# A change to a kernel

A Trainium2 kernel in Tile. Each change is traced through the code before it is run; then its result is given, and at the end why.

## The inputs

From the reference program:

~~~python
D_MODEL = 1024
BATCH = 1
SEQ = 1024
DEPTH = 2
DEC_BATCH = 8
DEC_SEQ = 1
PAST_LEN = 1024
PAGE_SIZE = 128
N_A_LAYERS = DEPTH // 2
N_B_LAYERS = DEPTH - N_A_LAYERS
CONV_WIDTH = 3
HEAD_DIM = 64
N_HEADS = D_MODEL // HEAD_DIM
N_KV_HEADS = N_HEADS // 4
GROUP = N_HEADS // N_KV_HEADS
WINDOW = 128
D_FF = -(-8 * D_MODEL // (3 * 256)) * 256
ROPE_THETA = 10000.0
EPS = 1e-6
kernel_name = "yoco_shortconv_swa_sink_decoder_step"
_drawn_inputs = setup_inputs
def setup_inputs(seed: int = 0) -> dict:
    key = jax.random.key(seed)
    ks = jax.random.split(key, 24)
    f32 = jnp.float32
    D = D_MODEL
    def nrm(k, shape, scale):
        return jax.random.normal(k, shape, f32) * scale
    def gain(k, shape):
        return 1.0 + 0.05 * jax.random.normal(k, shape, f32)
    return {
        "x_prompt": nrm(ks[0], (BATCH, SEQ, D), 1.0),
        "x_sample": nrm(ks[1], (DEC_BATCH, DEC_SEQ, D), 1.0),
        "cache_conv": nrm(ks[2], (N_A_LAYERS, DEC_BATCH, CONV_WIDTH - 1, D), 1.0),
        "cache_k": nrm(ks[3], (DEC_BATCH, WINDOW, N_KV_HEADS, HEAD_DIM), 1.0),
        "cache_v": nrm(ks[4], (DEC_BATCH, WINDOW, N_KV_HEADS, HEAD_DIM), 1.0),
        "norm_a": gain(ks[5], (N_A_LAYERS, D)),
        "w_in_a": nrm(ks[6], (N_A_LAYERS, D, 3 * D), D ** -0.5),
        "conv_w": nrm(ks[7], (N_A_LAYERS, CONV_WIDTH, D), CONV_WIDTH ** -0.5),
        "w_out_a": nrm(ks[8], (N_A_LAYERS, D, D), D ** -0.5),
        "norm_kv": gain(ks[9], (D,)),
        "w_kv": nrm(ks[10], (D, 2 * N_KV_HEADS * HEAD_DIM), D ** -0.5),
        "norm_b": gain(ks[11], (N_B_LAYERS, D)),
        "w_q": nrm(ks[12], (N_B_LAYERS, D, N_HEADS * HEAD_DIM), D ** -0.5),
        "w_o": nrm(ks[13], (N_B_LAYERS, N_HEADS * HEAD_DIM, D), (N_HEADS * HEAD_DIM) ** -0.5),
        "sinks": nrm(ks[14], (N_B_LAYERS, N_HEADS), 0.5),
        "norm_ffn": gain(ks[15], (DEPTH, D)),
        "w_gu": nrm(ks[16], (DEPTH, D, 2 * D_FF), D ** -0.5),
        "w_down": nrm(ks[17], (DEPTH, D_FF, D), D_FF ** -0.5),
        "norm_final": gain(ks[18], (D,)),
    }
def setup_inputs(seed=0):
    import zlib
    import numpy as np
    out = dict(_drawn_inputs(seed))
    spreads = {}
    factors = {'norm_b': 8.0, 'sinks': 30.143}
    for name, (base, spread) in spreads.items():
        noise = np.random.default_rng([zlib.crc32(name.encode()), seed]).standard_normal(out[name].shape)
        drawn = base * np.exp(spread * noise) if base else spread * noise
        out[name] = __import__('jax').numpy.asarray(drawn.astype(out[name].dtype))
    for name, factor in factors.items():
        out[name] = (out[name] * factor).astype(out[name].dtype)
    return out
~~~

## The kernel

This version passes the check below. Parts that the changes do not touch are left out, as marked.

~~~python
from contextlib import ExitStack
from functools import partial
import numpy as np
import concourse.bass as bass
import concourse.tile as tile
from concourse import mybir
from concourse._compat import with_exitstack
F32 = mybir.dt.float32
F32R = mybir.dt.float32r
I32 = mybir.dt.int32
AF = mybir.ActivationFunctionType
ALU = mybir.AluOpType
AX = mybir.AxisListType
P = 128
D = 1024
NC = D // P
SEQ = 1024
NS = 8
T = SEQ + NS
DFF = 2816
NJ = DFF // P
W = 128
NKV = 4
HD = 64
EPS = 1e-6
MAGIC = 1597463007.0
NEG = -3.0e38
TT = [(0, 384), (384, 768), (768, T)]
CONV_ROUNDS = [(0, 4), (4, 8)]
FFN_ROUNDS = [(0, 5), (5, 10), (10, 15), (15, 18), (18, 22)]
S_GAIN = 0
S_CONVW = 48
S_SINK = 72
S_SROW = 88
S_NEG = 89
S_N = 90
C_ID, C_ONE, C_MU, C_MC, C_MP = range(5)
@with_exitstack
def trunk_kernel(ctx, tc, A):
    nc = tc.nc
    V, S, G, PE, Q = nc.vector, nc.scalar, nc.gpsimd, nc.tensor, nc.sync
    const = ctx.enter_context(tc.tile_pool(name="const", bufs=1))
    nt = ctx.enter_context(tc.tile_pool(name="nt", bufs=2))
    wp = ctx.enter_context(tc.tile_pool(name="wp", bufs=3))
    dr = ctx.enter_context(tc.tile_pool(name="dr", bufs=1, space=bass.MemoryType.DRAM))
    x = const.tile([P, NC, T], F32, name="x")
    Hh = const.tile([P, NC, T], F32R, name="Hh")
    Hl = const.tile([P, NC, T], F32R, name="Hl")
    cst = const.tile([P, 5, P], F32, name="cst")
    sm = const.tile([P, S_N], F32, name="sm")
    inv = const.tile([P, T], F32, name="inv")
    inv_tok = const.tile([P, len(TT), 4], F32, name="inv_tok")
# ... lines 53 to 55 left out
    def bc(ap, n):
        return ap[:, None, :].broadcast_to([P, n, P])
    def gain(i, k):
        return sm[:, S_GAIN + i * NC + k : S_GAIN + i * NC + k + 1]
    def fetch(src, n):
        raw = wp.tile([P, 1024], F32, name="wraw", bufs=3)
        Q.dma_start(raw[:, :n], src)
        return raw
    def load_w(src, n, lo=V, rows=None, raw=None, parts=1):
        raw = fetch(src, n) if raw is None else raw
        wh = wp.tile([P, 1024], F32R, name="wh", bufs=4)
        wl = wp.tile([P, 1024], F32R, name="wl", bufs=4)
        if rows is not None:
            gi, k0, nk = rows
            g = sm[:, S_GAIN + gi * NC + k0 : S_GAIN + gi * NC + k0 + nk]
            r3 = raw[:, :n].rearrange("p (k c) -> p k c", k=nk)
            G.tensor_tensor(
                r3, r3, g[:, :, None].broadcast_to([P, nk, n // nk]), op=ALU.mult
            )
        for i in range(parts):
            c = slice(i * n // parts, (i + 1) * n // parts)
            S.activation(wh[:, c], raw[:, c], AF.Copy)
            lo.tensor_tensor(wl[:, c], raw[:, c], wh[:, c].bitcast(F32), op=ALU.subtract)
        return wh, wl
    pools = []
    def mm_tile():
        return pools[-1].tile([P, 512], F32, name="mm")
    pending = []
    def later(groups, fn):
        if groups:
            pending.append([groups, fn])
        else:
            fn()
    def tick():
        for p in pending:
            p[0] -= 1
        while pending and pending[0][0] <= 0:
            pending.pop(0)[1]()
    def mm3(out, wh, wl, col0, xs, part=None):
        n = len(xs)
        for i in range(n) if part is None else part:
            xh, xl = xs[i]
            c = slice(col0 + i * P, col0 + (i + 1) * P)
            PE.matmul(out, wh[:, c], xh, start=i == 0, stop=False)
            PE.matmul(out, wh[:, c], xl, start=False, stop=False)
            PE.matmul(out, wl[:, c], xh, start=False, stop=i == n - 1)
        if i == n - 1:
            tick()
    def h_chunks(a, b):
        return [(Hh[:, k, a:b], Hl[:, k, a:b]) for k in range(NC)]
    def split(hi, lo, src, eng=V):
        S.activation(hi, src, AF.Copy)
        eng.tensor_tensor(lo, src, hi.bitcast(F32), op=ALU.subtract)
    def new_acc():
        return nt.tile([P, 384], F32, name="acc")
    def sq_acc(acc, k, a, b, eng=None):
        w = b - a
        xc = x[:, k, a:b]
        sq = acc if k == 0 else nt.tile([P, 384], F32, name="sq")
        if eng is None:
            S.activation(sq[:, :w], xc, AF.Square)
        else:
            eng.tensor_tensor(sq[:, :w], xc, xc, op=ALU.mult)
        if k:
            G.tensor_tensor(acc[:, :w], acc[:, :w], sq[:, :w], op=ALU.add)
    def token_blocks(ti):
        w = TT[ti][1] - TT[ti][0]
        nb = w // P
        at = [(t * P, t * P, P) for t in range(nb)]
        if w % P:
            at.append((w - P, nb * P, w % P))
        return at
    def rms_tokens(acc, ti):
        at = token_blocks(ti)
        n = len(at)
        ps = mm_tile()
        for t, (o, _, _) in enumerate(at):
            PE.matmul(ps[:, t : t + 1], acc[:, o : o + P], ones[:, 0:1], start=True, stop=True)
        st = nt.tile([P, 2, 4], F32, name="nst", bufs=1)
        v, z = st[:, 0, :n], st[:, 1, :n]
        y = inv_tok[:, ti, :n]
        V.tensor_scalar(v, ps[:, :n], 1.0 / D, EPS, op0=ALU.mult, op1=ALU.add)
        V.tensor_scalar(
            y.bitcast(I32), v.bitcast(I32), -0.5, MAGIC, op0=ALU.mult, op1=ALU.add
        )
        for _ in range(3):
            V.tensor_tensor(z, y, y, op=ALU.mult)
            V.scalar_tensor_tensor(z, z, -0.5, v, op0=ALU.mult, op1=ALU.mult)
            V.scalar_tensor_tensor(y, z, 1.5, y, op0=ALU.add, op1=ALU.mult)
        dg = nt.tile([P, 384], F32, name="dg", bufs=1)
        for t, (_, c, m) in enumerate(at):
            V.tensor_scalar(
                dg[:, c : c + m], ident[:, P - m :], y[:, t : t + 1], None, op0=ALU.mult
            )
        return dg
    def spread(dg, ti):
        w = TT[ti][1] - TT[ti][0]
        ib = mm_tile()
        PE.matmul(ib[:, :w], ones, dg[:, :w], start=True, stop=True)
        return ib[:, :w]
    def stats(acc, ti, first, second, then=None):
        a, b = TT[ti]
        def one():
            dg = rms_tokens(acc, ti)
            def two():
                S.activation(inv[:, a:b], spread(dg, ti), AF.Copy)
                if then is not None:
                    then()
            later(second - first, two)
        later(first, one)
    def prep(k, a, b, gi):
        hi, lo, xc = Hh[:, k, a:b], Hl[:, k, a:b], x[:, k, a:b]
        if gi is None:
            split(hi, lo, xc)
        else:
            S.activation(hi, xc, AF.Copy, scale=gain(gi, k))
            V.scalar_tensor_tensor(
                lo, xc, gain(gi, k), hi.bitcast(F32), op0=ALU.mult, op1=ALU.subtract
            )
    def x_add(ps, m, a, b):
        V.tensor_tensor(x[:, m, a:b], ps, x[:, m, a:b], op=ALU.add)
    def down_round(hid, w_dram, nk, gi=None, after_tile=None):
        per = 8 // nk
        n = per * nk * P
        def unit(u):
            k = min(per, NC - u * per) * nk * P
            return load_w(w_dram[:, u * n : u * n + k], k)
        def part(w, m, a, b):
            ps = mm_tile()
            mm3(
                ps[:, : b - a], *w, (m % per) * nk * P,
                [(h[:, a:b], l[:, a:b]) for h, l in hid],
            )
            x_add(ps[:, : b - a], m, a, b)
        if after_tile is None:
            for m in range(NC):
                if m % per == 0:
                    w = unit(m // per)
                for a, b in TT:
                    part(w, m, a, b)
            return
        units = [unit(u) for u in range(-(-NC // per))]
        for ti, (a, b) in enumerate(TT):
            acc = new_acc()
            for m in range(NC):
                part(units[m // per], m, a, b)
                sq_acc(acc, m, a, b)
                if gi != "final":
                    prep(m, a, b, gi)
            after_tile(acc, ti)
    def conv_mixer():
        with tc.tile_pool(name="cv", bufs=2) as cv:
            us = cv.tile([P, NC, NS], F32, name="us", bufs=1)
            upre = cv.tile([P, 2, NS], F32, name="upre", bufs=1)
            ulast = cv.tile([P, NC, 2], F32, name="ulast", bufs=1)
            inv2 = cv.tile([P, T], F32, name="inv2", bufs=1)
            raw0 = start()
            cw = lambda i, j: sm[:, S_CONVW + i * 3 + j : S_CONVW + i * 3 + j + 1]
            cc = cv.tile([P, NC, 2, NS], F32, name="cin", bufs=1)
            Q.dma_start(cc, A["cconv"])
            def gate(cv, i, ti, pcxb, ub, hh, hl):
# ... lines 217 to 223 left out
                c = cv.tile([P, 384], F32, name="cc")
                V.tensor_tensor(c[:, :w], pc[:, :w], inv2[:, a:b], op=ALU.mult)
                V.tensor_tensor(ub[:, 2 + a : 2 + pb], px[:, :pw], c[:, :pw], op=ALU.mult)
                y = cv.tile([P, 384], F32, name="cy")
# ... lines 228 to 251 left out
            for i in range(NC):
# ... lines 253 to 259 left out
                ub = cv.tile([P, 2 + SEQ], F32, name="ub")
                G.memset(ub[:, 0:2], 0.0)
                hh = cv.tile([P, T], F32R, name="chh", bufs=4)
                hl = cv.tile([P, T], F32R, name="chl", bufs=4)
                for ti, (a, b) in enumerate(TT):
# ... lines 265 to 279 left out
                    else:
                        ev()
                hid.append((hh, hl))
                r0, r1 = CONV_ROUNDS[rnd]
                if i == r1 - 1:
                    after = None
                    if i == NC - 1:
                        after = lambda acc, ti: stats(acc, ti, 2, 4 if ti == 2 else 8)
                    down_round(hid, A[f"w_out{rnd}"], r1 - r0, 1, after)
                    hid = []
                    rnd += 1
            Q.dma_start(A["o_cp"], ulast)
            Q.dma_start(A["o_cs"], us)
    def ffn(layer, gi, after):
        with tc.tile_pool(name=f"ff{layer}", bufs=2) as ff:
            hid = []
            rnd = 0
            wg = A[f"w_gu{layer}"]
            for j in range(NJ):
                ug = load_w(wg[:, (2 * j) * 1024 : (2 * j + 1) * 1024], 1024)
                uu = load_w(wg[:, (2 * j + 1) * 1024 : (2 * j + 2) * 1024], 1024)
                hh = ff.tile([P, T], F32R, name="fhh", bufs=5)
                hl = ff.tile([P, T], F32R, name="fhl", bufs=5)
                for a, b in TT:
                    w = b - a
                    xs = h_chunks(a, b)
                    pg = mm_tile()
                    mm3(pg[:, :w], *ug, 0, xs)
                    sg = ff.tile([P, 384], F32, name="sg")
                    V.tensor_tensor(sg[:, :w], pg[:, :w], inv[:, a:b], op=ALU.mult)
                    S.activation(sg[:, :w], sg[:, :w], AF.Silu)
                    pu = mm_tile()
                    mm3(pu[:, :w], *uu, 0, xs)
                    h = ff.tile([P, 384], F32, name="fh")
                    V.tensor_tensor(h[:, :w], pu[:, :w], sg[:, :w], op=ALU.mult)
                    V.tensor_tensor(h[:, :w], h[:, :w], inv[:, a:b], op=ALU.mult)
                    split(hh[:, a:b], hl[:, a:b], h[:, :w])
                hid.append((hh, hl))
                r0, r1 = FFN_ROUNDS[rnd]
                if j == r1 - 1:
                    last = rnd == len(FFN_ROUNDS) - 1
                    down_round(
                        hid, A[f"w_down{layer}_{rnd}"], r1 - r0, gi,
                        after if last else None,
                    )
                    hid = []
                    rnd += 1
    def attention():
        qd = dr.tile([NKV, 2, 2, 32, 4, T], F32, name="qd")
        kd = dr.tile([2, 2, 32, NKV, T], F32, name="kd")
        with tc.tile_pool(name="at", bufs=1) as at:
            k2 = at.tile([P, NKV, SEQ], F32R, name="k2")
            with tc.tile_pool(name="ro", bufs=1) as ro:
                rotary_projections(ro, qd, kd, k2)
            first_psum.close()
            vt = {}
            with (
                tc.tile_pool(name="psa", bufs=3, space=bass.MemoryType.PSUM) as psp,
                tc.tile_pool(name="psb", bufs=1, space=bass.MemoryType.PSUM) as ps2,
                tc.tile_pool(name="bl", bufs=1) as bl,
            ):
                pools.append(psp)
                attend(ps2, at, bl, qd, kd, k2, vt)
    def rotary_projections(ro, qd, kd, k2):
        rope = ro.tile([P, 2, T], F32, name="rope")
        Q.dma_start(rope, A["rope"])
        def rope_pair(wa, wb, a, b, q_scale, first=False):
# ... lines 347 to 352 left out
            m = [ro.tile([P, 384], F32, name=f"rm{i}")[:, :w] for i in range(4)]
# ... lines 354 to 363 left out
            st = ro.tile([P, 4, 384], F32R, name="stg", bufs=2)[:, :, :w]
# ... lines 365 to 406 left out
    def attend(ps2, at, bl, qd, kd, k2, vt):
# ... lines 408 to 411 left out
        def value_rows(name, c0):
            ps = mm_tile()
            for k in range(NC):
                wh, wl = wv[k // 4]
                c = slice((k % 4) * 256, (k % 4 + 1) * 256)
                hh, hl = Hh[:, k, c0 : c0 + P], Hl[:, k, c0 : c0 + P]
                PE.matmul(ps[:, :256], hh, wh[:, c], start=k == 0, stop=False)
                PE.matmul(ps[:, :256], hl, wh[:, c], start=False, stop=False)
                PE.matmul(ps[:, :256], hh, wl[:, c], start=False, stop=k == NC - 1)
            vt[name] = at.tile([P, 256], F32, name=f"vt{name}")
            tok = inv_tok[:, 2, 2:3] if name == "s" else inv_tok[:, name // 3, name % 3 : name % 3 + 1]
            S.activation(vt[name], ps[:, :256], AF.Copy, scale=tok)
            if name == 7:
                Q.dma_start(A["o_vp"], vt[7])
            if name == "s":
                Q.dma_start(A["o_vn"], vt["s"][P - NS : P])
        def softmax_rows(comb, n):
            st = bl.tile([P, 3, 4], F32, name="st", bufs=3)
# ... lines 430 to 442 left out
        def new_comb():
            return bl.tile([P, 4, W + 1], F32, name="comb", bufs=3)
        class Block:
            def __init__(self, g, i):
                self.g, self.i = g, i
            def load(self):
                self.q = []
                t0 = self.i * W
                for hl in range(2):
                    t = bl.tile([P, 4, W], F32R, name=f"q{hl}", bufs=3)
                    for dup in range(2):
                        Q.dma_start(
                            t[64 * dup : 64 * dup + 64].bitcast(F32),
                            qd[self.g, hl, :, :, :, t0 : t0 + W].rearrange(
                                "ab d h t -> (ab d) h t"
                            ),
                        )
                    self.q.append(t)
            def scores(self):
                g, i = self.g, self.i
                sc = ps2.tile([P, 4, 256], F32, name="sc")
# ... lines 464 to 484 left out
            def turn(self):
                pt = ps2.tile([P, 4, W], F32, name="pt")
                for s in range(4):
                    PE.transpose(pt[:, s, :], self.comb[:, s, 0:W], ident)
                pc = bl.tile([P, 4, W], F32, name="pc", bufs=2)
                V.tensor_tensor(pc, pt, bc(cst[:, C_MC, :], 4), op=ALU.mult)
                self.pv = [(vt[self.i], pc)]
                if self.i:
                    pu = bl.tile([P, 4, W], F32, name="pu", bufs=2)
                    V.tensor_tensor(pu, pt, bc(cst[:, C_MP, :], 4), op=ALU.mult)
                    self.pv.append((vt[self.i - 1], pu))
            def values(self):
                g, t0 = self.g, self.i * W
                po = ps2.tile([P, 4, W], F32, name="po", bufs=2)
# ... lines 499 to 506 left out
        class Samples:
            def load(self):
                q0 = bl.tile([P, 2, 2, 8, NS], F32, name="qs")
                kn = bl.tile([P, 2, 2, NS], F32, name="kn")
                G.memset(q0, 0.0)
                for hl in range(2):
                    for g in range(NKV):
                        r = slice(64 * (g % 2), 64 * (g % 2) + 64)
                        Q.dma_start(
                            q0[r, hl, g // 2, 4 * (g % 2) : 4 * (g % 2) + 4, :],
                            qd[g, hl, :, :, :, SEQ:T].rearrange("ab d h t -> (ab d) h t"),
                        )
                    for par in range(2):
                        Q.dma_start(
                            kn[64 * par : 64 * par + 64, hl],
                            kd[hl, :, :, par::2, SEQ:T].rearrange("ab d g t -> (ab d) g t"),
                        )
                G.tensor_tensor(q0[:, 0], q0[:, 0], q0[:, 1], op=ALU.add)
                G.tensor_tensor(kn[:, 0], kn[:, 0], kn[:, 1], op=ALU.add)
                self.q = q0
                self.kc = []
                for h in range(2):
                    t = wp.tile([P, 4, 2, W], F32, name="wraw", bufs=3)
                    Q.dma_start(t, A["kcT"][:, 4 * h : 4 * h + 4])
                    G.tensor_copy(
                        t[:, :, :, W - 1],
                        kn[:, 0, :, 4 * h : 4 * h + 4].rearrange("p g n -> p n g"),
                    )
                    self.kc.append(t)
            def scores(self):
# ... lines 537 to 544 left out
                ss = nt.tile([P, P], F32, name="sq")
                S.activation(ss, sT[:, :P], AF.Copy)
                sc = ps2.tile([P, 4, 256], F32, name="sc")
# ... lines 548 to 552 left out
            def turn(self):
                pt = ps2.tile([P, 4, W], F32, name="pt")
                PE.transpose(pt[:, 0, :], self.comb[:, 0, 0:W], ident)
                self.pT = nt.tile([P, P], F32, name="sq")
                S.activation(self.pT, pt[:, 0, :], AF.Copy)
                self.vc = []
                for h in range(2):
                    t = wp.tile([P, 4, 256], F32, name="wraw", bufs=3)
# ... lines 561 to 565 left out
            def values(self):
                po = ps2.tile([P, 4, W], F32, name="po", bufs=2).rearrange("p a b -> p (a b)")
# ... lines 568 to 575 left out
                for g in range(NKV):
                    pr, par = g // 2, g % 2
                    r = slice(64 * par, 64 * par + 64)
                    split(
                        Hh[r, 4 * pr : 4 * pr + 4, SEQ:T], Hl[r, 4 * pr : 4 * pr + 4, SEQ:T],
                        po[r, pr, 4 * par : 4 * par + 4, :],
                    )
        def out_projection(ti):
            a, b = TT[ti]
            w = b - a
            acc = new_acc()
            xs = h_chunks(a, b)
            for m in range(NC):
                u = load_w(A["w_o"][:, m * 1024 : (m + 1) * 1024], 1024, lo=G)
                ps = mm_tile()
                for part in (range(0, 4), range(4, 8)):
                    mm3(ps[:, :w], *u, 0, xs, part)
                    yield
                x_add(ps[:, :w], m, a, b)
                sq_acc(acc, m, a, b)
            for m in range(NC):
                prep(m, a, b, 4)
            stats(acc, ti, 2, 4)
        def value_steps():
            for i in list(range(8)) + ["s"]:
                value_rows(i, T - W if i == "s" else i * W)
                yield
        fill = value_steps()
        left = 9
        def fill_in(n):
            nonlocal left
            for _ in range(n):
                next(fill, None)
                left -= 1
        work = []
        ends = []
        for a, b in TT:
            blocks = [Block(g, i) for i in range(a // W, min(b, SEQ) // W) for g in range(NKV)]
            if b == T:
                blocks.insert(2, Samples())
            work += blocks
            ends.append(len(work))
        for wk in work[:3]:
            wk.load()
        fill_in(3)
        work[0].scores()
# ... lines 622 to 624 left out
        ti = 0
        for i in range(len(work) + 1):
# ... lines 627 to 635 left out
            if i == ends[ti]:
                for _ in fill:
                    pass
                fill = out_projection(ti)
                left = 16
                ti += 1
        for _ in fill:
            pass
    def start():
        a, b = TT[0]
        warm = nt.tile([P, 2, 4], F32, name="nst", bufs=1)
        G.memset(warm, 0.0)
        S.activation(warm, warm, AF.Square)
        Q.dma_start(sm, A["small"])
        raw = [wp.tile([P, 1024], F32, name="wraw", bufs=3) for _ in range(3)]
        for k in range(NC):
            Q.dma_start(x[:, k, a:b], A["xT"][:, k, a:b])
            if k in (0, 2):
                c = slice(256 * k, 256 * k + 512)
                Q.dma_start(raw[0][:, c], A["w_in"][:, c])
            if k == 5:
                Q.dma_start(raw[1], A["w_in"][:, 1024:2048])
        Q.dma_start(raw[2], A["w_in"][:, 2048:3072])
        Q.dma_start(cst, A["cst"])
        for a, b in TT[1:]:
            Q.dma_start(x[:, :, a:b], A["xT"][:, :, a:b])
        return raw
    first_psum = ExitStack()
    pools.append(
        first_psum.enter_context(
            tc.tile_pool(name="ps1", bufs=8, space=bass.MemoryType.PSUM)
        )
    )
    conv_mixer()
    ffn(0, None, lambda acc, ti: stats(acc, ti, 2, 4 if ti == 2 else 8))
    attention()
    with tc.tile_pool(name="ps3", bufs=8, space=bass.MemoryType.PSUM) as psp:
        pools.append(psp)
        def final(acc, ti):
            a, b = TT[ti]
            last = b == T
            def one():
                dg = rms_tokens(acc, ti)
                if last:
                    while pending:
                        pending.pop(0)[1]()
                later(0 if last else 2 + ti, partial(two, dg))
            def two(dg):
                iv = spread(dg, ti)
                S.activation(inv[:, a:b], iv, AF.Copy)
                for n in range(4):
                    later(0 if last else n + ti, partial(scale, iv, 2 * n))
            def scale(iv, k0):
                for k in (k0, k0 + 1):
                    y = x[:, k, a:b]
                    if k in ((1, 4, 7), (), (4, 5))[ti]:
                        G.tensor_tensor(y, y, inv[:, a:b], op=ALU.mult)
                        S.activation(y, y, AF.Copy, scale=gain(5, k))
                    else:
                        V.scalar_tensor_tensor(
                            y, y, gain(5, k), iv, op0=ALU.mult, op1=ALU.mult
                        )
                Q.dma_start(A["o_y"][:, k0 : k0 + 2, a:b], x[:, k0 : k0 + 2, a:b])
            later(0 if last else 2, one)
        ffn(1, "final", final)
        Q.dma_start(A["o_ks"], A["cache_k"])
        Q.dma_start(A["o_vs"], A["cache_v"])
        Q.dma_start(A["o_c0"], A["cache_c"])
def _units(w, cols, nk, k0=0):
    return [
        w[(k0 + k) * P : (k0 + k + 1) * P, c] for c in cols for k in range(nk)
    ]
def _pack(parts):
    return np.ascontiguousarray(np.concatenate(parts, axis=1))
def _chunk_cols(m):
    return slice(m * P, (m + 1) * P)
def _prepare(i):
# ... lines 713 to 727 left out
    small.append(np.tile(sk, NS).reshape(P, 1))
# ... lines 729 to 748 left out
    chunks = [_chunk_cols(m) for m in range(NC)]
    for r, (r0, r1) in enumerate(CONV_ROUNDS):
        a[f"w_out{r}"] = _pack(_units(f["w_out_a"][0], chunks, r1 - r0, r0))
    for l in range(2):
        a[f"w_gu{l}"] = _pack(
            _units(
                f["w_gu"][l],
                [_chunk_cols(s * NJ + jj) for jj in range(NJ) for s in range(2)],
                NC,
            )
        )
        for r, (r0, r1) in enumerate(FFN_ROUNDS):
            a[f"w_down{l}_{r}"] = _pack(_units(f["w_down"][l], chunks, r1 - r0, r0))
    wk, wv = f["w_kv"][:, : NKV * HD], f["w_kv"][:, NKV * HD :]
    kcols = np.arange(NKV * HD).reshape(NKV, 2, 32).transpose(1, 2, 0).reshape(2, P)
    a["w_k"] = _pack(_units(wk, list(kcols), NC))
    a["w_v"] = _pack(_units(wv, [slice(0, 256)], NC))
    qc = np.arange(D).reshape(NKV, 4, 2, 32).transpose(0, 2, 3, 1)
# ... lines 767 to 783 left out
_OUTS = {
# ... lines 785 to 795 left out
def kernel(**inputs):
# ... lines 797 to 800 left out
    A = {
        n: nc.dram_tensor(n, v.shape, mybir.dt.from_np(v.dtype), kind="ExternalInput").ap()
        for n, v in arrays.items()
    }
    for n, s in _OUTS.items():
        A[n] = nc.dram_tensor(n, s, F32, kind="ExternalOutput").ap()
# ... lines 807 to 813 left out
    def heads(t):
        n = t.shape[-1]
        return np.asarray(t).reshape(32, NKV, 2, n).transpose(3, 1, 2, 0).reshape(n, NKV, HD)
# ... lines 817 to 827 left out
~~~

## The check

Each version is built for the chip and then run in the instruction-level simulator with its race detector on. The run must end, and the outputs must be finite and agree with the reference within bounds. A version can fail by a data race, a semaphore race, a deadlock, NaN or inf, wrong values, a read of memory that it has not written, or a refusal by the build. The simulator fills memory that was never written with NaN and refuses most reads of bytes that still belong to an earlier tile. Tile gives a tile its slot at its first write; tiles of one tag take their slots in the order in which the code first writes them, while other ready work may be reordered; a deadlock over slots is found when the kernel is built.

## Change 1, to the kernel above

~~~diff
--- before.py
+++ after.py
@@ -26,8 +26,13 @@
 MAGIC = 1597463007.0
 NEG = -3.0e38
 TT = [(0, 384), (384, 768), (768, T)]
+TH = T // 2
+TS = TH // 2
+FT = [(i * TS, (i + 1) * TS) for i in range(4)]
+NP = NJ // 2
 CONV_ROUNDS = [(0, 4), (4, 8)]
-FFN_ROUNDS = [(0, 5), (5, 10), (10, 15), (15, 18), (18, 22)]
+HID = [c for m in range(NP) for c in (m, m + NP)]
+FFN_ROUNDS = [(0, 4), (4, 8), (8, 12), (12, 16), (16, 18), (18, 22)]
 S_GAIN = 0
 S_CONVW = 48
 S_SINK = 72
@@ -43,6 +48,8 @@
     nt = ctx.enter_context(tc.tile_pool(name="nt", bufs=2))
     wp = ctx.enter_context(tc.tile_pool(name="wp", bufs=3))
     dr = ctx.enter_context(tc.tile_pool(name="dr", bufs=1, space=bass.MemoryType.DRAM))
+    xd = dr.tile([P, NC, T], F32, name="xd")
+    hd = dr.tile([NJ, P, 2, T], F32, name="hd")
     x = const.tile([P, NC, T], F32, name="x")
     Hh = const.tile([P, NC, T], F32R, name="Hh")
     Hl = const.tile([P, NC, T], F32R, name="Hl")
@@ -79,7 +86,10 @@
         return wh, wl
     pools = []
     def mm_tile():
-        return pools[-1].tile([P, 512], F32, name="mm")
+        pool, pairs = pools[-1]
+        if pairs:
+            return pool.tile([P, 2, 512], F32, name="mm2")[:, 0]
+        return pool.tile([P, 512], F32, name="mm")
     pending = []
     def later(groups, fn):
         if groups:
@@ -118,22 +128,21 @@
             eng.tensor_tensor(sq[:, :w], xc, xc, op=ALU.mult)
         if k:
             G.tensor_tensor(acc[:, :w], acc[:, :w], sq[:, :w], op=ALU.add)
-    def token_blocks(ti):
-        w = TT[ti][1] - TT[ti][0]
+    def token_blocks(w):
         nb = w // P
         at = [(t * P, t * P, P) for t in range(nb)]
         if w % P:
             at.append((w - P, nb * P, w % P))
         return at
-    def rms_tokens(acc, ti):
-        at = token_blocks(ti)
+    def rms_tokens(acc, w, y):
+        at = token_blocks(w)
         n = len(at)
         ps = mm_tile()
         for t, (o, _, _) in enumerate(at):
             PE.matmul(ps[:, t : t + 1], acc[:, o : o + P], ones[:, 0:1], start=True, stop=True)
-        st = nt.tile([P, 2, 4], F32, name="nst", bufs=1)
+        st = nt.tile([P, 3, 4], F32, name="nst", bufs=1)
         v, z = st[:, 0, :n], st[:, 1, :n]
-        y = inv_tok[:, ti, :n]
+        y = st[:, 2, :n] if y is None else y[:, :n]
         V.tensor_scalar(v, ps[:, :n], 1.0 / D, EPS, op0=ALU.mult, op1=ALU.add)
         V.tensor_scalar(
             y.bitcast(I32), v.bitcast(I32), -0.5, MAGIC, op0=ALU.mult, op1=ALU.add
@@ -148,17 +157,16 @@
                 dg[:, c : c + m], ident[:, P - m :], y[:, t : t + 1], None, op0=ALU.mult
             )
         return dg
-    def spread(dg, ti):
-        w = TT[ti][1] - TT[ti][0]
+    def spread(dg, w):
         ib = mm_tile()
         PE.matmul(ib[:, :w], ones, dg[:, :w], start=True, stop=True)
         return ib[:, :w]
     def stats(acc, ti, first, second, then=None):
         a, b = TT[ti]
         def one():
-            dg = rms_tokens(acc, ti)
+            dg = rms_tokens(acc, b - a, inv_tok[:, ti])
             def two():
-                S.activation(inv[:, a:b], spread(dg, ti), AF.Copy)
+                S.activation(inv[:, a:b], spread(dg, b - a), AF.Copy)
                 if then is not None:
                     then()
             later(second - first, two)
@@ -174,7 +182,48 @@
             )
     def x_add(ps, m, a, b):
         V.tensor_tensor(x[:, m, a:b], ps, x[:, m, a:b], op=ALU.add)
-    def down_round(hid, w_dram, nk, gi=None, after_tile=None):
+    k0, k1 = slice(0, 4), slice(4, 8)
+    extra = {}
+    owed = []
+    def extra_splits(s):
+        a0, b0 = FT[s]
+        a1, b1 = FT[2 + s]
+        for e, src in enumerate((x[:, k1, a1:b1], x[:, k0, a1:b1], x[:, k1, a0:b0])):
+            split(extra["h"][:, e, :, a0:b0], extra["l"][:, e, :, a0:b0], src)
+    def ffn_operands(ti):
+        s = ti % 2
+        a0, b0 = FT[s]
+        a1, b1 = FT[2 + s]
+        if ti < 2:
+            for k in (k0, k1):
+                split(Hh[:, k, a0:b0], Hl[:, k, a0:b0], x[:, k, a0:b0])
+            return
+        b11, b12, b21, b22 = (x[:, k, c] for k in (k0, k1) for c in (slice(a0, b0), slice(a1, b1)))
+        split(Hh[:, k1, a1:b1], Hl[:, k1, a1:b1], b22)
+        V.tensor_tensor(b11, b12, b11, op=ALU.subtract)
+        split(Hh[:, k0, a1:b1], Hl[:, k0, a1:b1], b11)
+        G.tensor_tensor(b12, b22, b12, op=ALU.subtract)
+        V.tensor_tensor(b22, b22, b11, op=ALU.subtract)
+        G.tensor_tensor(b21, b21, b22, op=ALU.subtract)
+        if extra:
+            extra_splits(s)
+        else:
+            owed.append(s)
+    def ffn_tile(acc, ti, gi, first, second):
+        a, b = FT[ti]
+        Q.dma_start(xd[:, :, a:b], x[:, :, a:b])
+        def one():
+            dg = rms_tokens(acc, b - a, None)
+            def two():
+                iv = spread(dg, b - a)
+                for k in range(NC):
+                    V.scalar_tensor_tensor(
+                        x[:, k, a:b], x[:, k, a:b], gain(gi, k), iv, op0=ALU.mult, op1=ALU.mult
+                    )
+                ffn_operands(ti)
+            later(second - first, two)
+        later(first, one)
+    def down_round(hid, w_dram, nk, gi=None, after_tile=None, tiles=TT):
         per = 8 // nk
         n = per * nk * P
         def unit(u):
@@ -195,12 +244,13 @@
                     part(w, m, a, b)
             return
         units = [unit(u) for u in range(-(-NC // per))]
-        for ti, (a, b) in enumerate(TT):
+        for ti in (0, 2, 1, 3) if tiles is FT else range(len(tiles)):
+            a, b = tiles[ti]
             acc = new_acc()
             for m in range(NC):
                 part(units[m // per], m, a, b)
                 sq_acc(acc, m, a, b)
-                if gi != "final":
+                if gi not in ("ffn", "final"):
                     prep(m, a, b, gi)
             after_tile(acc, ti)
     def conv_mixer():
@@ -282,64 +332,243 @@
                 hid.append((hh, hl))
                 r0, r1 = CONV_ROUNDS[rnd]
                 if i == r1 - 1:
-                    after = None
+                    after, tiles = None, TT
                     if i == NC - 1:
-                        after = lambda acc, ti: stats(acc, ti, 2, 4 if ti == 2 else 8)
-                    down_round(hid, A[f"w_out{rnd}"], r1 - r0, 1, after)
+                        tiles = FT
+                        after = lambda acc, ti: ffn_tile(acc, ti, 1, 2, 5)
+                    down_round(hid, A[f"w_out{rnd}"], r1 - r0, "ffn", after, tiles)
                     hid = []
                     rnd += 1
             Q.dma_start(A["o_cp"], ulast)
             Q.dma_start(A["o_cs"], us)
-    def ffn(layer, gi, after):
-        with tc.tile_pool(name=f"ff{layer}", bufs=2) as ff:
-            hid = []
-            rnd = 0
-            wg = A[f"w_gu{layer}"]
-            for j in range(NJ):
-                ug = load_w(wg[:, (2 * j) * 1024 : (2 * j + 1) * 1024], 1024)
-                uu = load_w(wg[:, (2 * j + 1) * 1024 : (2 * j + 2) * 1024], 1024)
-                hh = ff.tile([P, T], F32R, name="fhh", bufs=5)
-                hl = ff.tile([P, T], F32R, name="fhl", bufs=5)
-                for a, b in TT:
-                    w = b - a
-                    xs = h_chunks(a, b)
-                    pg = mm_tile()
-                    mm3(pg[:, :w], *ug, 0, xs)
-                    sg = ff.tile([P, 384], F32, name="sg")
-                    V.tensor_tensor(sg[:, :w], pg[:, :w], inv[:, a:b], op=ALU.mult)
-                    S.activation(sg[:, :w], sg[:, :w], AF.Silu)
-                    pu = mm_tile()
-                    mm3(pu[:, :w], *uu, 0, xs)
-                    h = ff.tile([P, 384], F32, name="fh")
-                    V.tensor_tensor(h[:, :w], pu[:, :w], sg[:, :w], op=ALU.mult)
-                    V.tensor_tensor(h[:, :w], h[:, :w], inv[:, a:b], op=ALU.mult)
-                    split(hh[:, a:b], hl[:, a:b], h[:, :w])
-                hid.append((hh, hl))
-                r0, r1 = FFN_ROUNDS[rnd]
-                if j == r1 - 1:
-                    last = rnd == len(FFN_ROUNDS) - 1
-                    down_round(
-                        hid, A[f"w_down{layer}_{rnd}"], r1 - r0, gi,
-                        after if last else None,
-                    )
-                    hid = []
-                    rnd += 1
-    def attention():
+    def pair_units(w_dram, own):
+        def load(n):
+            w = w_dram[:, n * 2048 : (n + 1) * 2048]
+            r1, r2 = fetch(w[:, 0:1024], 1024), fetch(w[:, 1024:2048], 1024)
+            if own(n) is None:
+                r3 = wp.tile([P, 1024], F32, name="wraw", bufs=3)
+                s1, s4 = r3[:, 0:512], r3[:, 512:1024]
+            else:
+                s1, s4 = own(n)
+            a11, a21 = r1[:, 0:512], r1[:, 512:1024]
+            a12, a22 = r2[:, 0:512], r2[:, 512:1024]
+            tiles = []
+            out = []
+            def parts(src):
+                if len(out) % 2 == 0:
+                    tiles.append(
+                        (
+                            wp.tile([P, 1024], F32R, name="wh", bufs=4),
+                            wp.tile([P, 1024], F32R, name="wl", bufs=4),
+                        )
+                    )
+                c = slice(512 * (len(out) % 2), 512 * (len(out) % 2) + 512)
+                wh, wl = tiles[-1][0][:, c], tiles[-1][1][:, c]
+                split(wh, wl, src)
+                out.append((wh, wl))
+            G.tensor_tensor(s1, a21, a22, op=ALU.add)
+            parts(a11)
+            G.tensor_tensor(a21, a11, a21, op=ALU.subtract)
+            parts(s1)
+            G.tensor_tensor(a11, s1, a11, op=ALU.subtract)
+            parts(a11)
+            G.tensor_tensor(s4, a12, a11, op=ALU.subtract)
+            parts(s4)
+            parts(a21)
+            parts(a12)
+            parts(a22)
+            return dict(zip((1, 5, 6, 3, 7, 2, 4), out))
+        return load
+    def gate_up(layer, ff):
+        def tmp(i):
+            return x[:, i // 2, (i % 2) * TH : (i % 2 + 1) * TH].rearrange(
+                "p (s c) -> p s c", s=2
+            )
+        def col(t, i):
+            return t[:, i * TH : (i + 1) * TH].rearrange("p (s c) -> p s c", s=2)
+        p1, p5 = col(inv, 0), col(inv, 1)
+        us = ff.tile([P, 2 * TH], F32, name="u23", bufs=1)
+        u2, u3 = col(us, 0), col(us, 1)
+        sg = {q: tmp(8 + i) for i, q in enumerate((11, 12, 21, 22))}
+        hi = {q: tmp(2 * i) for i, q in enumerate((11, 12, 21, 22))}
+        hv = {q: tmp(2 * i + 1) for i, q in enumerate((11, 12, 21, 22))}
+        def own(n):
+            if n < 2:
+                return None
+            k = 6 + n % 2
+            return x[:, k, 0:512], x[:, k, TH : TH + 512]
+        load = pair_units(A[f"w_gu{layer}"], own)
+        eh, el = extra["h"], extra["l"]
+        def operand(p, k, s):
+            c0, c1 = slice(*FT[s]), slice(*FT[2 + s])
+            if p in (1, 2, 3, 5):
+                k += 4 * (p in (2, 3))
+                c = c0 if p in (1, 2) else c1
+                return Hh[:, k, c], Hl[:, k, c]
+            e = (6, 7, 4).index(p)
+            return eh[:, e, k, c0], el[:, e, k, c0]
+        def group(ps, w, p, s, first):
+            wh, wl = w[p]
+            for k in range(4):
+                xh, xl = operand(p, k, s)
+                c = slice(k * P, (k + 1) * P)
+                for i, (lhs, rhs) in enumerate(((wh, xh), (wh, xl), (wl, xh))):
+                    PE.matmul(
+                        ps[:, s, :TS], lhs[:, c], rhs, start=first and k == 0 and i == 0,
+                        stop=k == 3 and i == 2, skip_group_check=not first,
+                    )
+            tick()
+        def finish(m, q, s):
+            S.activation(hi[q][:, s].bitcast(F32R), hv[q][:, s], AF.Copy)
+            V.tensor_tensor(
+                hv[q][:, s].bitcast(F32R), hv[q][:, s], hi[q][:, s], op=ALU.subtract
+            )
+            if s.stop == 2:
+                k = (11, 12, 21, 22).index(q)
+                c = slice(TH * (q % 2 == 0), TH * (q % 2 == 0) + TH)
+                Q.dma_start(
+                    hd[2 * m + (q > 20), :, :, c],
+                    x[:, k, :].rearrange("p (h c) -> p h c", h=2),
+                )
+        def gate_step(p, banks, s, m):
+            X, Y, Z = (b[:, s, :TS] for b in banks)
+            if p == 1:
+                S.activation(p1[:, s], X, AF.Copy)
+            elif p == 5:
+                S.activation(p5[:, s], Y, AF.Copy)
+            elif p == 6:
+                S.activation(u2[:, s], X, AF.Copy)
+            elif p == 3:
+                V.tensor_tensor(sg[12][:, s], Y, u2[:, s], op=ALU.add)
+                S.activation(sg[12][:, s], sg[12][:, s], AF.Silu)
+            elif p == 7:
+                S.activation(u3[:, s], X, AF.Copy)
+                G.tensor_tensor(sg[22][:, s], u3[:, s], p5[:, s], op=ALU.add)
+                S.activation(sg[22][:, s], sg[22][:, s], AF.Silu)
+            elif p == 2:
+                V.tensor_tensor(sg[11][:, s], Z, p1[:, s], op=ALU.add)
+                S.activation(sg[11][:, s], sg[11][:, s], AF.Silu)
+            else:
+                S.activation(sg[21][:, s], X, AF.Silu)
+        def up_step(p, banks, s, m):
+            X, Y, Z = (b[:, s, :TS] for b in banks)
+            if p == 1:
+                S.activation(p1[:, s], X, AF.Copy)
+            elif p == 5:
+                S.activation(p5[:, s], Y, AF.Copy)
+            elif p == 6:
+                S.activation(u2[:, s], X, AF.Copy)
+            elif p == 3:
+                V.tensor_tensor(hv[12][:, s], Y, u2[:, s], op=ALU.add)
+                V.tensor_tensor(hv[12][:, s], hv[12][:, s], sg[12][:, s], op=ALU.mult)
+                finish(m, 12, s)
+            elif p == 7:
+                S.activation(u3[:, s], X, AF.Copy)
+                G.tensor_tensor(hv[22][:, s], u3[:, s], p5[:, s], op=ALU.add)
+                G.tensor_tensor(hv[22][:, s], hv[22][:, s], sg[22][:, s], op=ALU.mult)
+                finish(m, 22, s)
+            elif p == 2:
+                V.tensor_tensor(hv[11][:, s], Z, p1[:, s], op=ALU.add)
+                V.tensor_tensor(hv[11][:, s], hv[11][:, s], sg[11][:, s], op=ALU.mult)
+                finish(m, 11, s)
+            else:
+                V.tensor_tensor(hv[21][:, s], X, sg[21][:, s], op=ALU.mult)
+                finish(m, 21, s)
+        bank = {1: 0, 6: 0, 7: 0, 4: 0, 5: 1, 3: 1, 2: 2}
+        for n in range(2 * NP):
+            m, step = n // 2, up_step if n % 2 else gate_step
+            w = load(n)
+            banks = [pools[-1][0].tile([P, 2, 512], F32, name="mm2") for _ in range(3)]
+            for subs in ((0,), (1,)) if n == 0 else ((0, 1),):
+                for p in (1, 2, 5, 3, 6, 7, 4) if n == 0 else (1, 5, 6, 3, 7, 2, 4):
+                    for s in subs:
+                        group(banks[bank[p]], w, p, s, p in (1, 2, 5))
+                    sl = slice(subs[0], subs[-1] + 1)
+                    if n or p != 3:
+                        step(p, banks, sl, m)
+                    if n == 0 and p == 6:
+                        step(3, banks, sl, m)
+    def ffn(layer, gi, after, lead=None):
+        with ExitStack() as es:
+            ff = es.enter_context(tc.tile_pool(name=f"ff{layer}", bufs=1, reuse_waits="tile"))
+            for n in "hl":
+                extra[n] = ff.tile([P, 3, 4, TH], F32R, name=f"ex{n}")
+            while owed:
+                extra_splits(owed.pop(0))
+            pools.append(
+                (
+                    es.enter_context(
+                        tc.tile_pool(
+                            name=f"pf{layer}", bufs=4, space=bass.MemoryType.PSUM,
+                            reuse_waits="tile",
+                        )
+                    ),
+                    True,
+                )
+            )
+            if lead is not None:
+                lead()
+            gate_up(layer, ff)
+            extra.clear()
+            pools.pop()
+        for k in range(NC):
+            Q.dma_start(x[:, k], xd[:, k])
+        psum = ExitStack()
+        psp = psum.enter_context(
+            tc.tile_pool(
+                name=f"pd{layer}", bufs=8, space=bass.MemoryType.PSUM, reuse_waits="tile"
+            )
+        )
+        pools.append((psp, False))
+        with tc.tile_pool(name=f"fd{layer}", bufs=1, reuse_waits="tile") as fd:
+            for r, (r0, r1) in enumerate(FFN_ROUNDS):
+                last = r == len(FFN_ROUNDS) - 1
+                hid = []
+                for j in range(r0, r1):
+                    if last:
+                        h = fd.tile([P, T], F32R, name=f"hh{j - r0}")
+                        l = fd.tile([P, T], F32R, name=f"hl{j - r0}")
+                    else:
+                        k = 4 * (r % 2) + j - r0
+                        h, l = Hh[:, k], Hl[:, k]
+                    Q.dma_start(h.bitcast(F32), hd[j, :, 0])
+                    Q.dma_start(l.bitcast(F32), hd[j, :, 1])
+                    hid.append((h, l))
+                down_round(hid, A[f"w_down{layer}_{r}"], r1 - r0, gi, after if last else None)
+        return psum
+    def out_projection(ti):
+        a, b = FT[ti]
+        w = b - a
+        acc = new_acc()
+        xs = h_chunks(a, b)
+        for m in range(NC):
+            u = load_w(A["w_o"][:, m * 1024 : (m + 1) * 1024], 1024, lo=G)
+            ps = mm_tile()
+            for part in (range(0, 4), range(4, 8)):
+                mm3(ps[:, :w], *u, 0, xs, part)
+                yield
+            x_add(ps[:, :w], m, a, b)
+            sq_acc(acc, m, a, b)
+        ffn_tile(acc, ti, 4, 2, 4)
+    def attention(psum):
         qd = dr.tile([NKV, 2, 2, 32, 4, T], F32, name="qd")
         kd = dr.tile([2, 2, 32, NKV, T], F32, name="kd")
         with tc.tile_pool(name="at", bufs=1) as at:
             k2 = at.tile([P, NKV, SEQ], F32R, name="k2")
             with tc.tile_pool(name="ro", bufs=1) as ro:
                 rotary_projections(ro, qd, kd, k2)
-            first_psum.close()
+            psum.close()
+            pools.pop()
             vt = {}
             with (
                 tc.tile_pool(name="psa", bufs=3, space=bass.MemoryType.PSUM) as psp,
                 tc.tile_pool(name="psb", bufs=1, space=bass.MemoryType.PSUM) as ps2,
                 tc.tile_pool(name="bl", bufs=1) as bl,
             ):
-                pools.append(psp)
-                attend(ps2, at, bl, qd, kd, k2, vt)
+                pools.append((psp, False))
+                rest = attend(ps2, at, bl, qd, kd, k2, vt)
+                pools.pop()
+        return rest
     def rotary_projections(ro, qd, kd, k2):
         rope = ro.tile([P, 2, T], F32, name="rope")
         Q.dma_start(rope, A["rope"])
@@ -580,22 +809,6 @@
                         Hh[r, 4 * pr : 4 * pr + 4, SEQ:T], Hl[r, 4 * pr : 4 * pr + 4, SEQ:T],
                         po[r, pr, 4 * par : 4 * par + 4, :],
                     )
-        def out_projection(ti):
-            a, b = TT[ti]
-            w = b - a
-            acc = new_acc()
-            xs = h_chunks(a, b)
-            for m in range(NC):
-                u = load_w(A["w_o"][:, m * 1024 : (m + 1) * 1024], 1024, lo=G)
-                ps = mm_tile()
-                for part in (range(0, 4), range(4, 8)):
-                    mm3(ps[:, :w], *u, 0, xs, part)
-                    yield
-                x_add(ps[:, :w], m, a, b)
-                sq_acc(acc, m, a, b)
-            for m in range(NC):
-                prep(m, a, b, 4)
-            stats(acc, ti, 2, 4)
         def value_steps():
             for i in list(range(8)) + ["s"]:
                 value_rows(i, T - W if i == "s" else i * W)
@@ -607,14 +820,9 @@
             for _ in range(n):
                 next(fill, None)
                 left -= 1
-        work = []
-        ends = []
-        for a, b in TT:
-            blocks = [Block(g, i) for i in range(a // W, min(b, SEQ) // W) for g in range(NKV)]
-            if b == T:
-                blocks.insert(2, Samples())
-            work += blocks
-            ends.append(len(work))
+        work = [Block(g, i) for i in range(SEQ // W) for g in range(NKV)]
+        work.insert(26, Samples())
+        ends = [12, 20, 29, len(work)]
         for wk in work[:3]:
             wk.load()
         fill_in(3)
@@ -639,8 +847,7 @@
                 fill = out_projection(ti)
                 left = 16
                 ti += 1
-        for _ in fill:
-            pass
+        return fill
     def start():
         a, b = TT[0]
         warm = nt.tile([P, 2, 4], F32, name="nst", bufs=1)
@@ -660,50 +867,54 @@
         for a, b in TT[1:]:
             Q.dma_start(x[:, :, a:b], A["xT"][:, :, a:b])
         return raw
-    first_psum = ExitStack()
-    pools.append(
-        first_psum.enter_context(
-            tc.tile_pool(name="ps1", bufs=8, space=bass.MemoryType.PSUM)
-        )
-    )
-    conv_mixer()
-    ffn(0, None, lambda acc, ti: stats(acc, ti, 2, 4 if ti == 2 else 8))
-    attention()
-    with tc.tile_pool(name="ps3", bufs=8, space=bass.MemoryType.PSUM) as psp:
-        pools.append(psp)
-        def final(acc, ti):
-            a, b = TT[ti]
-            last = b == T
-            def one():
-                dg = rms_tokens(acc, ti)
-                if last:
-                    while pending:
-                        pending.pop(0)[1]()
-                later(0 if last else 2 + ti, partial(two, dg))
-            def two(dg):
-                iv = spread(dg, ti)
-                S.activation(inv[:, a:b], iv, AF.Copy)
-                for n in range(4):
-                    later(0 if last else n + ti, partial(scale, iv, 2 * n))
-            def scale(iv, k0):
-                for k in (k0, k0 + 1):
-                    y = x[:, k, a:b]
-                    if k in ((1, 4, 7), (), (4, 5))[ti]:
-                        G.tensor_tensor(y, y, inv[:, a:b], op=ALU.mult)
-                        S.activation(y, y, AF.Copy, scale=gain(5, k))
-                    else:
-                        V.scalar_tensor_tensor(
-                            y, y, gain(5, k), iv, op0=ALU.mult, op1=ALU.mult
-                        )
-                Q.dma_start(A["o_y"][:, k0 : k0 + 2, a:b], x[:, k0 : k0 + 2, a:b])
-            later(0 if last else 2, one)
-        ffn(1, "final", final)
-        Q.dma_start(A["o_ks"], A["cache_k"])
-        Q.dma_start(A["o_vs"], A["cache_v"])
-        Q.dma_start(A["o_c0"], A["cache_c"])
+    def final(acc, ti):
+        a, b = TT[ti]
+        last = b == T
+        def one():
+            dg = rms_tokens(acc, b - a, inv_tok[:, ti])
+            if last:
+                while pending:
+                    pending.pop(0)[1]()
+            later(0 if last else 2 + ti, partial(two, dg))
+        def two(dg):
+            iv = spread(dg, b - a)
+            S.activation(inv[:, a:b], iv, AF.Copy)
+            for n in range(4):
+                later(0 if last else n + ti, partial(scale, iv, 2 * n))
+        def scale(iv, k0):
+            for k in (k0, k0 + 1):
+                y = x[:, k, a:b]
+                if k in ((1, 4, 7), (), (4, 5))[ti]:
+                    G.tensor_tensor(y, y, inv[:, a:b], op=ALU.mult)
+                    S.activation(y, y, AF.Copy, scale=gain(5, k))
+                else:
+                    V.scalar_tensor_tensor(
+                        y, y, gain(5, k), iv, op0=ALU.mult, op1=ALU.mult
+                    )
+            Q.dma_start(A["o_y"][:, k0 : k0 + 2, a:b], x[:, k0 : k0 + 2, a:b])
+        later(0 if last else 2, one)
+    def finish_tile(rest):
+        for _ in rest:
+            pass
+    with tc.tile_pool(name="ps1", bufs=8, space=bass.MemoryType.PSUM) as psp:
+        pools.append((psp, False))
+        conv_mixer()
+        pools.pop()
+    psum = ffn(0, None, lambda acc, ti: stats(acc, ti, 2, 4 if ti == 2 else 8))
+    rest = attention(psum)
+    psum = ffn(1, "final", final, partial(finish_tile, rest))
+    psum.close()
+    Q.dma_start(A["o_ks"], A["cache_k"])
+    Q.dma_start(A["o_vs"], A["cache_v"])
+    Q.dma_start(A["o_c0"], A["cache_c"])
 def _units(w, cols, nk, k0=0):
     return [
         w[(k0 + k) * P : (k0 + k + 1) * P, c] for c in cols for k in range(nk)
+    ]
+def _quarters(w, pairs):
+    return [
+        w[(4 * h + k) * P : (4 * h + k + 1) * P, _chunk_cols(m)]
+        for pair in pairs for h in range(2) for m in pair for k in range(4)
     ]
 def _pack(parts):
     return np.ascontiguousarray(np.concatenate(parts, axis=1))
@@ -751,14 +962,11 @@
         a[f"w_out{r}"] = _pack(_units(f["w_out_a"][0], chunks, r1 - r0, r0))
     for l in range(2):
         a[f"w_gu{l}"] = _pack(
-            _units(
-                f["w_gu"][l],
-                [_chunk_cols(s * NJ + jj) for jj in range(NJ) for s in range(2)],
-                NC,
-            )
+            _quarters(f["w_gu"][l], [(s * NJ + m, s * NJ + m + NP) for m in range(NP) for s in range(2)])
         )
+        down = f["w_down"][l].reshape(NJ, P, D)[HID].reshape(DFF, D)
         for r, (r0, r1) in enumerate(FFN_ROUNDS):
-            a[f"w_down{l}_{r}"] = _pack(_units(f["w_down"][l], chunks, r1 - r0, r0))
+            a[f"w_down{l}_{r}"] = _pack(_units(down, chunks, r1 - r0, r0))
     wk, wv = f["w_kv"][:, : NKV * HD], f["w_kv"][:, NKV * HD :]
     kcols = np.arange(NKV * HD).reshape(NKV, 2, 32).transpose(1, 2, 0).reshape(2, P)
     a["w_k"] = _pack(_units(wk, list(kcols), NC))
~~~

### Trace

1. The diff in order:
- Constants: `TH`=516, `TS`=258, four `FT` tiles, `HID` order, six `FFN_ROUNDS`.
- DRAM tiles `xd`, `hd`. `pools` holds pairs; tag `mm2` is two banks wide.
- `token_blocks`, `rms_tokens` and `spread` take widths; `nst` grows to [P,3,4].
- `ffn_operands`, `extra_splits` and `ffn_tile` normalise `x` in place and form sums.
- `down_round` takes tiles in order 0,2,1,3; conv's last round uses it.
- `pair_units` and `gate_up`: seven products over three PSUM tiles, scratch in `x`.
- `ffn` reloads `x` from `xd` and hidden rows from `hd`.
- `out_projection` moves out; `ends`=[12,20,29,33]; its last generator runs as `lead`.
- Weights repacked by `_quarters` and `HID`.

2. Weight layout. `_quarters` emits half 0 column m, half 0 m+11, half 1 m, half 1 m+11, each 4·128 columns. So `r1` holds A11,A21 and `r2` A12,A22, as `load` names them. `load(n)` with n=2m+s gives gate, then up. The zip (1,5,6,3,7,2,4) maps A11, S1=A21+A22, S2=S1−A11, S4=A12−S2, S3=A11−A21, A12, A22. In-place order matters: `a21` is overwritten after `s1` read it and before `a11` changes. Consistent.

3. Are the moving operands right? For s: H holds B11,B21 in the left columns, and B22 at k1 right. `b11`=B12−B11=T1 goes to k0 right. Then `b12`=B22−B12=T3, `b22`=B22−T1=T2, `b21`=B21−T2. Extras e=0,1,2 are T2,T3,T4, matching `(6, 7, 4).index(p)`. The G read of `b22` precedes the V overwrite in code, and the dependency on the same tile orders them.

4. Products. X takes P1, +P6 (`u2`), +P7 (`u3`), +P4. Y takes P5, then P3; Z takes P2. C11=Z+p1, C12=Y+u2, C22=u3+p5, C21=X: the Winograd identities, with the sign of T4 flipped so P4 adds. Each `s` index is its own 2 KiB bank. Only p in (1,2,5) starts; the Trainium skill's PSUM page says later matmuls without the first flag accumulate where bits are set, and allows a synchronised mid-group read. Each copy is written before the next product on that bank, so the tracked read holds that matmul back.

5. First trip, n=0. Order 1,2,5,3,6,7,4 for s=0, then s=1. P3 needs `u2`, written at p=6; `if n or p != 3` defers it and `step(3...)` follows p=6. Y's P5 was copied out at its own step, before P3. Closed.

6. Is the last tile's statistic late? Layer 0: ti=3 is pending with 2, then 3 more. Ticks 1..5 are groups p1,p2,p5,p3,p6 of s=0, so `ffn_operands(3)` is emitted before any s=1 group. `extra` is set, so `extra_splits(1)` runs there. Tile 2 fired earlier with `extra` empty; `owed`=[0] is paid at the start of `ffn`. Layer 1: tile 2 fires on tick 4 of `lead`, tile 3 on group p3 of s=0. Both precede their readers.

7. Does `x` scratch clobber data not yet split? At n=0, s=0, `sg` lies in x[4..5], columns 0:258 or 516:774, which are FT[0] and FT[2], already split. s=1 writes FT[1]/FT[3] after step 6's call. `hi`/`hv` use x[0..3] from n=1; `own` uses x[6..7] from n=2 and n=0,1 take a `wraw` slot. No overlap: `sg` 8..11 gives k=4,5.

8. PSUM slots: `mm2` 4×2 banks = 8. At n=0, X, Z, then the statistic tile after group 2, then Y: four. The spread tile takes the statistic's slot, released by `V.tensor_scalar`. Middle n: X takes the spare, Y and Z the released ones. `wh`: four tiles for seven parts, four slots. No cycle. The down pools hold 8 single banks.

9. Statistics at w=258: blocks (0,0,128),(128,128,128),(130,256,2). `ident[:, 126:]` picks tokens 256,257. `y` in `st[:, 2, :3]` does not touch `inv_tok`, which `value_rows` still needs. Right.

10. Hidden rows. q=11,12 write hd[2m] left/right, 21,22 write hd[2m+1]. DMA source x[:,k] split in two halves is hi, lo. At n=21 the last index is 21. `HID` permutes the down weights likewise. `Hh[:, k]` with k=4·(r%2)+j−r0: r=4 uses 0,1; r=5 uses separate `hh`/`hl`, so `prep` overwrites only rounds already read. nk=2 gives per=4, n=1024. `xd` had all four FT ranges written before normalisation in `ffn_tile`; the reload reads them.

11. Attention. FT[0] ends at 258 and needs blocks 0..2: 12. 516 needs block 4: 20. 774 needs block 6: 28 plus Samples at 26 gives 29. Total 33. The loop's printed tail creates `out_projection(3)` at i=33, the last trip, so it is returned unstarted and holds no tile of the closed `psa`. `ffn_operands(1)` writes 258..516 of H only after that tile's projection; later blocks write from 640 up.

12. SBUF in bytes during `gate_up`: x,Hh,Hl 99072; cst 2560; sm 384; inv 4128; inv_tok 64; acc and sq 6144; dg 1536; nst 64; wp 11·4096=45056; ex 2·24768=49536; u23 4128. Sum 212672 against about 208 KiB. It fits narrowly if the partly omitted setup (lines 53 to 55) adds no tile; `ones` and `ident` have their constants in `cst`. This is the tightest point.

13. Operands: GpSimd additions touch only `x`, `u3`, `p5`, weights, all SBUF. Vector ops take one PSUM tensor each (`Y`,`Z`,`X`, `iv`). `bitcast(F32R)` writes into `x` are read as F32 of equal size. The hi/lo DMA into `h.bitcast(F32)` follows the form used for `q` tiles.

14. Removed gain and `inv` factors: `ffn_tile` multiplies by gain and spread once, so silu(gate)·up needs no further scaling. `inv` becomes scratch and is rewritten by `stats` before the rotary stage reads it.

15. Weighing. No printed fault was met. The riskiest new access is the in-place use of `x` as scratch while tile 3 is outstanding, closed by the s=0-first order at n=0. The remaining exposure is the narrow SBUF margin and builder options such as `reuse_waits` and `skip_group_check`. The forecast is a pass.

Verdict before the run: it passes the check (chance of passing: 77 in 100).

### Result

The version passed the check. It also gave the right result on a Trainium2 chip.

## Why change 1 passed

A near version read memory that it had not written, or went out of bounds:

~~~text
RuntimeError: Attempt to read data for sbuf tensor u23_3636 (id: 257) accessed memory that's potentially conflicting with
  - cy_2844 (line 277, id: 202)
~~~

From that version to this one:

~~~diff
--- before.py
+++ after.py
@@ -484,5 +484,9 @@
                     for s in subs:
                         group(banks[bank[p]], w, p, s, p in (1, 2, 5))
-                    step(p, banks, slice(subs[0], subs[-1] + 1), m)
+                    sl = slice(subs[0], subs[-1] + 1)
+                    if n or p != 3:
+                        step(p, banks, sl, m)
+                    if n == 0 and p == 6:
+                        step(3, banks, sl, m)
     def ffn(layer, gi, after, lead=None):
         with ExitStack() as es:
~~~

The narrowest place is the first trip of `gate_up`. For `n == 0` the products run in the order `(1, 2, 5, 3, 6, 7, 4)`, unlike the later `(1, 5, 6, 3, 7, 2, 4)`, so product 3 comes before product 6. Its gate step computes `V.tensor_tensor(sg[12][:, s], Y, u2[:, s], op=ALU.add)`, while `u2` gets its first bytes only from product 6's step, `S.activation(u2[:, s], X, AF.Copy)`.

The passing version skips the step with `if n or p != 3:` and runs it under `if n == 0 and p == 6:`, after that copy. Waiting costs nothing: product 5 was copied out of Y before product 3 was added, and no later product of the same half writes Y.

The near version called `step(p, banks, ...)` at once. Its message names a read of `u23`, the tile behind `u2`, in bytes last held by `cy`, a tile of the closed conv pool. That is the read of `u2` before its write. The message names only the tile, but product 3's step is the one read of it that this order places before the write: `u3`, its other half, is written in the same step that reads it. The rule comes from the check: most reads, this one among them, need bytes written under their own tile.

Running the whole first half before the second on this trip also leaves room for the last `ffn_tile` work. In layer 0 its operands are emitted at the fifth tick, inside product 6 of the first half, before any second-half group.

The trace in hindsight. Step 5 decided it: it named `u2`, its writer at p=6 and the deferred `step(3...)`, exactly what the near version lacks. Steps 6 and 7 close the pending last tile; recounting gives five ticks in layer 0 and four in layer 1, and `sg` in x[4] and x[5]. Step 12 recounts to 212672 bytes, narrowly within about 208 KiB.



Step 12 rested on left-out setup lines and step 11 partly on the left-out loop body. The pass settles that the build found room and accepted `reuse_waits` and `skip_group_check`; the separate chip run shows that the result is right there.

To carry over. When a first trip runs accumulated products in another order than later trips, list for each product's step every scratch tile that it reads, and check that the step writing it has already run in that order.
